# A change to a kernel

A Trainium2 kernel in raw Bass for eight cores. Each change is traced through the code before it is run; then its result is given, and at the end why.

## The inputs

From the reference program:

~~~python
D_MODEL = 1024
BATCH = 8
SEQ = 2048
DEPTH = 2
HEAD_DIM = 64
CONV_CH = D_MODEL // 4
LRU_WIDTH = D_MODEL // 4
LRU_HEADS = LRU_WIDTH // HEAD_DIM
ATT_WIDTH = D_MODEL // 2
ATT_HEADS = ATT_WIDTH // HEAD_DIM
D_MIX = CONV_CH + LRU_WIDTH + ATT_WIDTH
D_IN_PROJ = 2 * CONV_CH + 2 * LRU_WIDTH + 3 * ATT_WIDTH
IN_SPLITS = (CONV_CH, 2 * CONV_CH, 2 * CONV_CH + LRU_WIDTH, 2 * CONV_CH + 2 * LRU_WIDTH,
             2 * CONV_CH + 2 * LRU_WIDTH + ATT_WIDTH, 2 * CONV_CH + 2 * LRU_WIDTH + 2 * ATT_WIDTH)
CONV_KERNEL = 31
LRU_CONV_KERNEL = 4
LRU_C = 8.0
DILATED_PATTERNS = ((128, 1), (512, 4), (2048, 16))
ROPE_THETA = 10000.0
N_MEM = 256
MEM_HEADS = 4
MEM_HEAD_DIM = D_MODEL // MEM_HEADS
D_FF = 2816
FFN_CONV_KERNEL = 3
EPS = 1e-6
def setup_inputs(seed: int = 0) -> dict:
    key = jax.random.key(seed)
    ks = iter(jax.random.split(key, 40))
    L = DEPTH
    f32 = jnp.float32
    def nrm(shape, fan_in):
        return jax.random.normal(next(ks), shape, f32) * (fan_in ** -0.5)
    def gain(shape):
        return 1.0 + 0.05 * jax.random.normal(next(ks), shape, f32)
    def bias(shape):
        return 0.02 * jax.random.normal(next(ks), shape, f32)
    x = jax.random.normal(next(ks), (BATCH, SEQ, D_MODEL), f32)
    mem = jax.random.normal(next(ks), (BATCH, N_MEM, D_MODEL), f32)
    u = jax.random.uniform(next(ks), (L, LRU_WIDTH), f32, 0.9, 0.999)
    a0 = u ** (1.0 / LRU_C)
    lru_lambda = jnp.log(a0) - jnp.log1p(-a0)
    blk = LRU_WIDTH // LRU_HEADS
    return {
        "x": x,
        "mem": mem,
        "g_mix_pre": gain((L, D_MODEL)),
        "w_in": nrm((L, D_MODEL, D_IN_PROJ), D_MODEL),
        "conv_w": nrm((L, CONV_KERNEL, CONV_CH), CONV_KERNEL),
        "conv_b": bias((L, CONV_CH)),
        "conv_ln_g": gain((L, CONV_CH)),
        "conv_ln_b": bias((L, CONV_CH)),
        "lru_conv_w": nrm((L, LRU_CONV_KERNEL, LRU_WIDTH), LRU_CONV_KERNEL),
        "lru_conv_b": bias((L, LRU_WIDTH)),
        "lru_w_a": nrm((L, LRU_HEADS, blk, blk), blk),
        "lru_b_a": bias((L, LRU_WIDTH)),
        "lru_w_i": nrm((L, LRU_HEADS, blk, blk), blk),
        "lru_b_i": bias((L, LRU_WIDTH)),
        "lru_lambda": lru_lambda,
        "w_out": nrm((L, D_MIX, D_MODEL), D_MIX),
        "g_mix_post": gain((L, D_MODEL)),
        "g_mem_pre": gain((L, D_MODEL)),
        "g_mem_kv": gain((L, D_MODEL)),
        "w_mem_q": nrm((L, D_MODEL, D_MODEL), D_MODEL),
        "w_mem_kv": nrm((L, D_MODEL, 2 * D_MODEL), D_MODEL),
        "w_mem_o": nrm((L, D_MODEL, D_MODEL), D_MODEL),
        "g_mem_post": gain((L, D_MODEL)),
        "g_ffn_pre": gain((L, D_MODEL)),
        "w_up": nrm((L, D_MODEL, 2 * D_FF), D_MODEL),
        "ffn_conv_w": nrm((L, FFN_CONV_KERNEL, 2 * D_FF), FFN_CONV_KERNEL),
        "ffn_conv_b": bias((L, 2 * D_FF)),
        "w_down": nrm((L, D_FF, D_MODEL), D_FF),
        "g_ffn_post": gain((L, D_MODEL)),
    }
~~~

## The kernel

This version passes the check below. Parts that the changes do not touch are left out, as marked.

~~~python
import contextlib
import numpy as np
import concourse.bass as bass
import concourse.mybir as mybir
from concourse.bass_utils import run_bass_kernel_spmd
F32 = mybir.dt.float32
BF16 = mybir.dt.bfloat16
AF = mybir.ActivationFunctionType
ALU = mybir.AluOpType
S = 2048
D = 1024
NL = 2
TB = 512
# ... lines 14 to 17 left out
HT = 1024
# ... lines 19 to 23 left out
for _n, _w in [("g_mix_pre", 8), ("g_mix_post", 8), ("g_mem_pre", 8), ("g_mem_kv", 8), ("g_mem_post", 8),
               ("g_ffn_pre", 8), ("g_ffn_post", 8), ("conv_w", 64), ("conv_b", 2), ("conv_ln_g", 2),
               ("conv_ln_b", 2), ("lru_conv_w", 8), ("lru_conv_b", 2), ("lru_b_a", 2), ("lru_b_i", 2),
               ("lru_lambda", 2), ("ffn_conv_w", 132), ("ffn_conv_b", 44)]:
    PC[_n] = _o
# ... lines 29 to 35 stand in the diff
              "den", "pn", "am", "bm", "wk0", "wk1", "wk2", "wk3", "wq0", "wq1", "wo0", "wo1", "ug", "halo", "tap", "gelu", "fix", "g", "wd0", "wd1", "wd2", "out"]
def tbs(tb):
    return slice(tb * TB, (tb + 1) * TB)
def hts(h):
    return slice(h * HT, (h + 1) * HT)
class Book:
# ... lines 42 to 48 left out
    def hit(self, sem, *events, by=1):
        self.count[sem] += by
        for e in events:
            self.spot[e] = (sem, self.count[sem])
        return self.handles[sem], by
    def due(self, engine, *events):
        args = []
        for e in events:
            if self.past is None:
                continue
            sem, value = self.past.spot[e]
            if self.seen.get((engine, sem), 0) < value:
                self.seen[(engine, sem)] = value
                args.append((self.handles[sem], value))
        return args
    def open_tile(self, tile, banks=1, hold=False, at=None):
        b = self.next_bank if at is None else at
        while at is None and b % banks or any(b + i in self.held for i in range(banks)):
            b = (b + 1) % 8
        self.next_bank = (b + banks) % 8
        emptied = []
        for i in range(b, b + banks):
            if i in self.in_bank and ("emptied", self.in_bank[i]) not in emptied:
                emptied.append(("emptied", self.in_bank[i]))
            self.in_bank[i] = tile
            if hold:
                self.held[i] = tile
        self.bank_of[tile] = b
        return b, emptied
    def close_tile(self, tile):
        self.held = {b: t for b, t in self.held.items() if t != tile}
# ... lines 80 to 87 left out
    def slot(self, ring, key):
        return (self if self.past is None else self.past).slot_of.get((ring, key), 0)
class Weave:
# ... lines 91 to 99 left out
    def tick(self):
        for one in list(self.sides):
            if one[1] > 0:
                one[1] -= 1
            else:
                one[1] = one[2] - 1
                self.step(one)
# ... lines 107 to 109 left out
                self.step(one)
class Weights:
    def __init__(self):
# ... lines 113 to 119 stand in the diff
                self.order += [("up", l, h, gc, which) for gc in range(NGC) for which in range(2)]
        self.index = {w: n for n, w in enumerate(self.order)}
        self.asked = 0
    def slot(self, w):
        return self.index[w] % 4
def program(nc, bk, wts, dr, sb, psum):
    ps = [psum[:, b * TB:(b + 1) * TB] for b in range(8)]
    XH, HH, PAR, MSK, MEAN, IDENT, CST = (sb[n] for n in ("XH", "HH", "PAR", "MSK", "MEAN", "IDENT", "CST"))
    SQY, SQX, RS, WS = (sb[n] for n in ("SQY", "SQX", "RS", "WS"))
    WV, VS, GW, CSN, RT, QT, KT, VR, PP, P2, OS, R2, CA = (
        sb[n] for n in ("WV", "VS", "GW", "CSN", "RT", "QT", "KT", "VR", "PP", "P2", "OS", "R2", "CA"))
    UPB, STG, X4, TAPS, EYE, SGT, AC, BG, BX = (sb[n] for n in ("UPB", "STG", "X4", "TAPS", "EYE", "SGT", "AC", "BG", "BX"))
    UBS, US, T1S, T2S, T3S = (sb[n] for n in ("UBS", "US", "T1S", "T2S", "T3S"))
    SQ = SQY.rearrange("p a t -> p (a t)").rearrange("p (a t) -> p a t", a=4)
    MT, MN, KM, VM, AM, BM, PM, DN, WK, WQ, WO = (sb[n] for n in ("MT", "MN", "KM", "VM", "AM", "BM", "PM", "DN", "WK", "WQ", "WO"))
    G, WD, GT, UU, YFX, FIX = (sb[n] for n in ("G", "WD", "GT", "UU", "YFX", "FIX"))
    YFH = [HH[h].rearrange("p c t -> p (c t)").bitcast(F32).rearrange("p (c t) -> p c t", c=4) for h in range(2)]
    EPSAP, ONEAP = CST[:, 0:1], CST[:, 1:2]
    def par(l, name, i=0):
        c = PC[name] + i
        return PAR[:, l, c:c + 1]
# ... lines 141 to 154 left out
    def pe_stat_y(pe, nm):
        tile = ("norm", nm)
        b, emptied = bk.open_tile(tile, 2, hold=True)
        for c in range(8):
# ... lines 159 to 162 left out
            mm.then_inc(*bk.hit("full", ("sq_used", nm, c), *([("full", tile)] if c == 7 else [])))
            yield
        bk.close_tile(tile)
    def pe_stat_x(pe, nm):
        tile = ("norm", nm)
        b, emptied = bk.open_tile(tile, 2, hold=True)
        for c in range(8):
            for tq in range(2):
                for w in bk.due("pe", ("consts",), ("sq", nm, c, tq), *(emptied if c == 0 else [])):
                    pe.wait_ge(*w)
                pe.matmul(ps[b + tq], MEAN, SQX[:, bk.slot("sqx", (nm, c, tq)), :], start=c == 0, stop=c == 7).then_inc(
                    *bk.hit("full", ("sq_used", nm, c, tq), *([("full", tile)] if c == 7 and tq == 1 else [])))
            yield
        bk.close_tile(tile)
    def act_root(act, nm, width=HT):
        tile = ("norm", nm)
        b = bk.bank(tile)
        slot, prev = bk.take("rs", 2, nm)
        for w in bk.due("act", ("consts",), ("full", tile), *[("rs_used", key) for key in prev]):
            act.wait_ge(*w)
        act.activation(out=RS[:, slot, 0:width], in_=psum[:, b * TB:b * TB + width], func=AF.Ln, bias=EPSAP, scale=1.0).then_inc(
            *bk.hit("rs", ("rs_ln", nm), ("emptied", tile)))
        for w in bk.due("act", ("rs_ln", nm)):
            act.wait_ge(*w)
        act.activation(out=RS[:, slot, 0:width], in_=RS[:, slot, 0:width], func=AF.Exp, scale=-0.5).then_inc(
            *bk.hit("rs", ("rs", nm)))
    def act_root_side(act, nm):
        act_root(act, nm)
        yield
    def act_pre(act, nm):
        l, kind, h = nm
# ... lines 194 to 201 stand in the diff
                    *bk.hit("sq", ("sq", nm, c, tq)))
# ... lines 203 to 220 stand in the diff
        return [("full", ("cs", l, h, 3, 1))] if kind == "ffn_pre" else []
    def dve_pre(dve, nm):
        l, kind, h = nm
        for c in range(8):
            for w in bk.due("dve", ("rs", nm), x_made(nm, c), *h_free(nm)):
                dve.wait_ge(*w)
            dve.scalar_tensor_tensor(out=HH[h][:, c, :], in0=XH[h][:, c, :], scalar=par(l, "g_" + kind, c),
                                     in1=RS[:, bk.slot("rs", nm), :], op0=ALU.mult, op1=ALU.mult).then_inc(
                *bk.hit("h", ("h", l, kind, c, h), *([("rs_used", nm)] if c == 7 else [])))
            yield
    def dve_post(dve, nm, src):
        l, kind, h = nm
        def scale(c):
            for w in bk.due("dve", ("rs", nm), ("y", l, kind, h, c)):
                dve.wait_ge(*w)
            dve.scalar_tensor_tensor(out=src(h, c), in0=src(h, c), scalar=par(l, "g_" + kind, c), in1=RS[:, bk.slot("rs", nm), :],
                                     op0=ALU.mult, op1=ALU.mult).then_inc(
                *bk.hit("ynorm", ("ynorm", nm, c), *([("rs_used", nm)] if c == 7 else [])))
        scale(0)
        for c in range(8):
# ... lines 241 to 244 left out
            dve.tensor_tensor(out=XH[h][:, c, :], in0=XH[h][:, c, :], in1=src(h, c), op=ALU.add).then_inc(
                *bk.hit("x", ("x", nm, c), ("y_used", l, kind, h, c)))
            yield
    def run(side):
        for _ in side:
            pass
# ... lines 251 to 253 left out
    def by(side, n):
# ... lines 255 to 258 left out
        b, emptied = bk.open_tile(tile)
        s = wts.slot(w)
        for kc in range(8):
# ... lines 262 to 264 left out
        mm.then_inc(*bk.hit("full", ("full", tile), *([("w_used", w)] if used else [])))
    def pe_half(pe, tile, w, rhs, events):
        b, emptied = bk.open_tile(tile, 2)
        s = wts.slot(w)
        for tq in range(2):
# ... lines 270 to 273 left out
        mm.then_inc(*bk.hit("full", ("full", tile), ("w_used", w)))
# ... lines 275 to 281 left out
    def pool_feed(pool, last):
        while wts.asked <= min(last, len(wts.order) - 1):
            n = wts.asked
            w = wts.order[n]
            for x in bk.due("pool", *([("w_used", wts.order[n - 4])] if n >= 4 else [])):
                pool.wait_ge(*x)
            pool.dma_start(out=WS[:, n % 4, :, :], in_=w_source(w)).then_inc(*bk.hit("ws%d" % (n % 4), ("w", w), by=16))
            wts.asked += 1
# ... lines 290 to 295 stand in the diff
            pe_half(pe, ("y", l, kind, h, oc), (wname, l, h, oc), lambda kc, tq: src(kc)[:, tbs(2 * h + tq)], lambda kc: mixed_made(l, h, kc))
            weave.tick()
    def act_y(act, l, kind, h, oc, dst, before):
        tile = ("y", l, kind, h, oc)
        nm = (l, kind, h)
        slot, prev = bk.take("sqy", 2, (nm, oc))
        for w in bk.due("act", ("full", tile), *[("sq_used", *key) for key in prev]):
            act.wait_ge(*w)
        act.activation(out=SQY[:, slot, :], in_=pair(bk.bank(tile)), func=AF.Square).then_inc(*bk.hit("sq", ("sq", nm, oc)))
# ... lines 305 to 307 left out
    def act_proj_out(act, weave, l, kind, h, free):
        for oc in range(8):
            act_y(act, l, kind, h, oc, yt, free(oc))
            weave.tick()
# ... lines 312 to 328 stand in the diff
            if h and i == 2:
                pe_gates(pe, l, 1)
        for ch in range(2):
# ... lines 332 to 337 left out
    def pe_tiles(pe, l, h, some):
        for name, ch, w in some:
            for tq in range(2):
                tb = 2 * h + tq
                pe_proj(pe, (name, l, ch, tb), ("in", l, h, w), h_rhs(tb), h_events(l, "mix_pre", tb), used=tq == 1)
    def pe_v(pe, l, blk):
        tile = ("v", l, blk)
        h, i = blk // 8, blk % 8
        b, emptied = bk.open_tile(tile)
        for kc in range(8):
            for w in bk.due("pe", *((("wv", l), *emptied) if kc == 0 else ()), ("h", l, "mix_pre", kc, h)):
                pe.wait_ge(*w)
            mm = pe.matmul(ps[b], HH[h][:, kc, 128 * i:128 * i + 128], WV[:, kc, :], start=kc == 0, stop=kc == 7)
# ... lines 351 to 357 stand in the diff
        for i in range(8):
            if i % 4 == 0:
                act_b(act, l, h, i // 4)
# ... lines 361 to 364 left out
            blk = 8 * h + i
# ... lines 366 to 368 left out
            act.copy(out=VS[:, blk % 2, :, :].rearrange("p a c -> p (a c)"), in_=ps[bk.bank(tile)]).then_inc(
# ... lines 370 to 379 left out
            act.dma_start(out=dr["vd"][:, 128 * blk:128 * blk + 128, :].rearrange("a t c -> t a c"), in_=VS[:, blk % 2, :, :]).then_inc(
                *bk.hit("vd%d" % (blk % 2), ("v_out", l, blk), by=16))
        for ch in range(2):
            for tq in range(2):
                tb = 2 * h + tq
                tile = ("a_gate", l, ch, tb)
                before = [("glu", l, *glu_at(4 * h + 2 * ch + tq - 2))] if 4 * h + 2 * ch + tq >= 2 else []
                for w in bk.due("act", ("full", tile), *stored(l, 0), *before):
                    act.wait_ge(*w)
                act.activation(out=SGT[:, tq, :], in_=ps[bk.bank(tile)], func=AF.Sigmoid).then_inc(
# ... lines 390 to 392 left out
    def act_b(act, l, h, ch):
        for tq in range(2):
            tb = 2 * h + tq
            tile = ("b_x", l, ch, tb)
            for w in bk.due("act", ("full", tile), *stored(l, 0)):
                act.wait_ge(*w)
            act.copy(out=BX[:, ch, 4 + tb * TB:4 + (tb + 1) * TB], in_=ps[bk.bank(tile)]).then_inc(
                *bk.hit("bx", ("bx", l, ch, tb), ("emptied", tile)))
        for tq in range(2):
            tb = 2 * h + tq
            tile = ("b_gate", l, ch, tb)
            for w in bk.due("act", ("full", tile)):
                act.wait_ge(*w)
            act.activation(out=BG[:, ch, tbs(tb)], in_=ps[bk.bank(tile)], func=AF.Gelu_apprx_tanh).then_inc(
                *bk.hit("bg", ("bg", l, ch, tb), ("emptied", tile)))
    def glu_at(n):
        return (n % 4) // 2, 2 * (n // 4) + n % 2
    def stored(l, h):
# ... lines 411 to 424 stand in the diff
                weave.tick()
                if h:
                    dve_lru(dve, l, 2 * i + qk)
# ... lines 428 to 430 left out
        if h == 0:
# ... lines 432 to 434 left out
            dve.memset(UPB[:, :, 0:32], 0.0).then_inc(*bk.hit("glu", ("upad", l)))
            dve.memset(BX[:, :, 0:4], 0.0).then_inc(*bk.hit("glu", ("bpad", l)))
        for ch in range(2):
            for tq in range(2):
# ... lines 439 to 442 left out
                dve.tensor_tensor(out=UPB[:, ch, 32 + tb * TB:32 + (tb + 1) * TB], in0=ps[bk.bank(tile)], in1=SGT[:, tq, :],
                                  op=ALU.mult).then_inc(*bk.hit("glu", ("glu", l, ch, tb), ("emptied", tile)))
# ... lines 445 to 465 left out
    def dve_taps(dve, l):
# ... lines 467 to 469 left out
        for ch in range(2):
            c0 = PC["conv_w"] + 32 * ch
            taps = PAR[:, l, c0:c0 + 32].unsqueeze(2).to_broadcast([128, 32, 32])
            eye = EYE.unsqueeze(1).to_broadcast([128, 32, 32])
            dve.tensor_tensor(out=TAPS[ch].rearrange("p c a j -> p (c a) j"), in0=eye, in1=taps, op=ALU.mult).then_inc(
                *bk.hit("diag", ("diag", l, ch)))
    def rotation(h, g, tq, qk):
        n = 4 * (2 * g + tq) // 2 + qk
        return n, n % 4
    def moved(l, h):
        return [("moved", l, h, n) for n in range(8)]
    def dve_rope(dve, l, h, g, tq, qk):
        tb = 2 * h + tq
        n, slot = rotation(h, g, tq, qk)
        for i, (ab, cs) in enumerate(((0, 0), (1, 1), (0, 1), (1, 0))):
            tile = ("rope", l, g, tb, qk, ab)
            for w in bk.due("dve", ("full", tile), ("csn", l, tb), *([("rot", l, h, n - 1, i // 2)] if n else [])):
                dve.wait_ge(*w)
            dve.tensor_tensor(out=RT[:, i, :], in0=ps[bk.bank(tile)], in1=CSN[:, tq, cs, :], op=ALU.mult).then_inc(
                *bk.hit("rope", ("rope", l, h, n, i), *([("emptied", tile)] if i >= 2 else [])))
        for ab in range(2):
            before = [("moved", l, h, n - 4)] if n >= 4 else [("h", l, "mix_pre", 7, 1), *stored(l, h)] if h else stored(l, h)
            for w in bk.due("dve", ("rope", l, h, n, 2 * ab + 1), *before):
                dve.wait_ge(*w)
            dve.tensor_tensor(out=STG[h][:, slot, ab, :], in0=RT[:, 2 * ab, :], in1=RT[:, 2 * ab + 1, :],
                              op=(ALU.subtract, ALU.add)[ab]).then_inc(*bk.hit("rot", ("rot", l, h, n, ab)))
    def pool_project(pool, l):
# ... lines 497 to 503 stand in the diff
        for a in range(4):
            pool.dma_start(out=GW[:, a, :], in_=dr["gw"][l, a]).then_inc(*bk.hit("gw", ("gw", l), by=16))
        pool_feed(pool, wts.index[("in", l, 1, 4)])
        for w in bk.due("pool", ("sq_used", (l, "mix_pre", 1), 7, 1)):
            pool.wait_ge(*w)
        pool.dma_start(out=MSK.rearrange("p a t -> p (a t)"), in_=dr["msk"]).then_inc(*bk.hit("masks", ("masks", l), by=16))
        pool_feed(pool, wts.index[("in", l, 1, 9)])
        pool_ub(pool, l, 0)
        pool_feed(pool, wts.index[("in", l, 1, 11)])
        pool_a2(pool, l, 0)
        pool_feed(pool, wts.index[("in", l, 1, 15)])
        pool_ub(pool, l, 1)
        pool_feed(pool, wts.index[("in", l, 1, 1)])
# ... lines 517 to 524 stand in the diff
            else:
                before = [("y_used", l - 1, "ffn_post", 0, 7)] if l else []
            for w in bk.due("sp", *before):
                sp.wait_ge(*w)
# ... lines 529 to 535 stand in the diff
                    *bk.hit("xin4", *[("x_in", 1, i) for i in range(4)], by=16))
        if h:
            for n in range(3):
                sp_taps(sp, l, n)
        for i, (g, tq) in enumerate(GROUPS):
            for qk in range(2):
                n, slot = rotation(h, g, tq, qk)
                for w in bk.due("sp", ("rot", l, h, n, 0), ("rot", l, h, n, 1)):
                    sp.wait_ge(*w)
                for hd in range(4):
                    for ab in range(2):
                        at = 64 * (hd % 2) + 32 * ab
                        sp.dma_start(out=(QT, KT)[qk][at:at + 32, 2 * g + hd // 2, tbs(2 * h + tq)],
                                     in_=STG[h][32 * hd:32 * hd + 32, slot, ab, :]).then_inc(*bk.hit("mv%d" % slot, ("moved", l, h, n), by=16))
                blk = 8 * h + 2 * i + qk
                if l and h == 0:
                    sp_store_x(sp, l, 1, blk)
    def sp_store_x(sp, l, h, c):
        for w in bk.due("sp", ("x", (l - 1, "ffn_post", h), c)):
            sp.wait_ge(*w)
        sp.dma_start(out=dr["xd"][h, c], in_=XH[h][:, c, :]).then_inc(*bk.hit("xst%d" % h, ("x_stored", l, h), by=16))
# ... lines 557 to 561 left out
    def unit_parts(u):
# ... lines 563 to 565 left out
        if pat == 0:
            i0 = 4 * m + 2 * i
            blk = [slice(128 * n, 128 * n + 128) for n in range(i0 - 1, i0 + 2)]
# ... lines 569 to 596 left out
        b, emptied = bk.open_tile(tile, 2, at=2 * (t % 2))
# ... lines 598 to 607 left out
        mm.then_inc(*bk.hit("full", ("full", tile)))
# ... lines 609 to 646 left out
        mm.then_inc(*bk.hit("full", ("pv_done", l, u), *([("full", tile), ("full", sums)] if t in LAST else []),
                            *([("v_used", l, p, pat)] if m == 3 and i == 1 else [])))
    def pe_beside(pe, l, t):
        for tb in range(NTB):
# ... lines 651 to 677 left out
            mm.then_inc(*bk.hit("full", ("full", tile)))
    def pe_ln(pe, l, tb, kind):
        tile = (kind, l, tb)
        b, emptied = bk.open_tile(tile, at=7)
# ... lines 682 to 685 left out
        mm.then_inc(*bk.hit("full", ("full", tile)))
# ... lines 687 to 697 left out
            mm.then_inc(*bk.hit("full", ("full", tile), *([("lru_full", l, it)] if a else [])))
    def pe_gate(pe, l, it, n):
        ch, hf = it_at(it)
        a, tq = n // 2, n % 2
        tile = ("lru", l, it, n)
        b, emptied = bk.open_tile(tile, at=6)
        for w in bk.due("pe", *emptied, ("gw", l), ("ub", l, it)):
            pe.wait_ge(*w)
        pe.matmul(ps[6], GW[:, 2 * a + ch, :], UBS[hf][:, tbs(tq)], start=True, stop=True).then_inc(
            *bk.hit("full", ("full", tile), *([("lru_full", l, it)] if n == 3 else [])))
    def act_mix(act, l):
        for t in range(NU + 8):
            if t < NU:
# ... lines 711 to 713 left out
                dst, before = p_tile(l, u)
# ... lines 715 to 721 left out
    def act_den(act, l, p, m):
# ... lines 723 to 726 left out
        act.activation(out=R2[:, n % 2, :], in_=ps[5], func=AF.Ln, scale=float(D)).then_inc(*bk.hit("rinv", ("r_ln", l, p, m), ("emptied", tile)))
# ... lines 728 to 731 left out
        for tb in range(NTB):
# ... lines 733 to 762 left out
    def act_conv(act, l, tb, ch):
# ... lines 764 to 766 left out
        act.activation(out=AC[tb % 2][:, ch, :], in_=ps[6 + ch], func=AF.Identity, bias=par(l, "conv_b", ch), scale=1.0).then_inc(
            *bk.hit("conv", ("conv", l, ch, tb), ("emptied", tile)))
    def act_ln_log(act, l, tb):
        tile = ("norm", l, tb)
        for w in bk.due("act", ("full", tile), *([("scaled", l, 1, tb - 2)] if tb >= 2 else [])):
            act.wait_ge(*w)
        act.activation(out=RS[:, tb % 2, 0:TB], in_=ps[7], func=AF.Ln, bias=EPSAP, scale=D / 256.0).then_inc(
            *bk.hit("rs", ("ln_ln", l, tb), ("emptied", tile)))
    def act_ln_root(act, l, tb):
        for w in bk.due("act", ("ln_ln", l, tb)):
            act.wait_ge(*w)
        act.activation(out=RS[:, tb % 2, 0:TB], in_=RS[:, tb % 2, 0:TB], func=AF.Exp, scale=-0.5).then_inc(*bk.hit("rs", ("ln_rs", l, tb)))
    def act_silu_e(act, l, tb, ch):
        for w in bk.due("act", ("scaled", l, ch, tb), ("lam", l), *([("cat", l, ch, tb - 1)] if tb else [])):
            act.wait_ge(*w)
        act.activation(out=RS[:, ch, TB:HT], in_=AC[tb % 2][:, ch, :], func=AF.Exp, bias=CST[:, 14 + ch:15 + ch], scale=CST[:, 12 + ch:13 + ch]).then_inc(
# ... lines 783 to 793 left out
    def act_lambda(act, l):
        for w in bk.due("act", ("par",), ("consts",)):
            act.wait_ge(*w)
        act.activation(out=CST[:, 4:6], in_=PAR[:, l, PC["lru_lambda"]:PC["lru_lambda"] + 2], func=AF.Exp, scale=-1.0).then_inc(
            *bk.hit("lam", ("lam_e", l)))
        for w in bk.due("act", ("lam_e", l)):
            act.wait_ge(*w)
        act.activation(out=CST[:, 4:6], in_=CST[:, 4:6], func=AF.Ln, bias=ONEAP, scale=1.0).then_inc(*bk.hit("lam", ("lam_l", l)))
    def act_gates(act, l, it):
        ch, hf = it_at(it)
        for a in range(2):
            tile = ("lru", l, it, a)
            for w in bk.due("act", ("full", tile), ("lam", l), *([("lru_out", l, 0)] if it else [])):
                act.wait_ge(*w)
            act.activation(out=(T1S, T3S)[a][hf], in_=pair(bk.bank(tile)), func=AF.Exp, bias=CST[:, 8 + 2 * a + ch:9 + 2 * a + ch], scale=-1.0).then_inc(
                *bk.hit("gate", ("gate_e", l, it, a), ("emptied", tile)))
        act_gate_ln(act, l, it, 0)
        act_gate_exp(act, l, it)
        act_decay(act, l, it)
        act_gate_ln(act, l, it, 1)
    def act_gate(act, l, it, n):
        ch, hf = it_at(it)
        a, tq = n // 2, n % 2
# ... lines 817 to 819 left out
        act.activation(out=(T1S, T3S)[a][hf][:, tbs(tq)], in_=ps[6], func=AF.Exp, bias=CST[:, 8 + 2 * a + ch:9 + 2 * a + ch], scale=-1.0).then_inc(
# ... lines 821 to 846 left out
    def pool_ub(pool, l, it):
        before = [("lru_full", l, it - 1)] if it % 2 else [("full", ("norm", (l - 1, "ffn_post", 1)))] if it == 0 and l else []
# ... lines 849 to 851 left out
    def pool_a2(pool, l, it):
# ... lines 853 to 855 left out
        pool.tensor_tensor(out=T1S[hf], in0=T2S[hf], in1=T2S[hf], op=ALU.mult).then_inc(*bk.hit("a2", ("a2", l, it)))
    def pool_mix(pool, l):
        for t in range(NU + 8):
            for tb in range(NTB):
# ... lines 860 to 862 left out
                if k in (9, 17):
# ... lines 864 to 866 left out
                    pool.tensor_copy(out=SQ[:, ch, :], in_=AC[tb % 2][:, ch, :]).then_inc(*bk.hit("sqp", ("mean_in", l, ch, tb)))
                if k == 17 + 2 * tb and tb % 2 == 0:
                    pool_a2(pool, l, 2 + tb // 2)
                if k == 20:
                    for ch in range(2):
# ... lines 872 to 874 left out
                        pool.tensor_tensor(out=SQ[:, 2 + ch, :], in0=a, in1=a, op=ALU.mult).then_inc(*bk.hit("sqp", ("norm_in", l, ch, tb)))
    def dve_mix(dve, l):
        for t in range(NU + 8):
            if 1 <= t <= NU:
                dve_mask(dve, l, t - 1)
            if t - LAG in LAST:
# ... lines 881 to 885 left out
                dve.tensor_copy(out=OS[:, n % 2, :], in_=ps[4]).then_inc(
                    *bk.hit("o_out", ("o_out", l, p, m), ("emptied", tile)))
            if t - LAG - 1 in LAST:
# ... lines 889 to 892 left out
                dve.tensor_tensor(out=QT[:, p, tbs(m)], in0=OS[:, n % 2, :], in1=R2[:, n % 2, :], op=ALU.mult).then_inc(
# ... lines 894 to 903 left out
    def dve_lambda(dve, l):
# ... lines 905 to 909 left out
        dve.tensor_scalar(out=CST[:, 4:6], in0=CST[:, 4:6], scalar1=-8.0, scalar2=None, op0=ALU.mult, op1=ALU.bypass).then_inc(
            *bk.hit("lamv", ("lam", l)))
    def dve_beside(dve, l, t):
        for tb in range(NTB):
# ... lines 914 to 920 left out
            if k in (25, 26):
# ... lines 922 to 924 left out
                dve.tensor_tensor(out=AC[tb % 2][:, ch, :], in0=AC[tb % 2][:, ch, :], in1=RS[:, tb % 2, 0:TB], op=ALU.mult).then_inc(
                    *bk.hit("ln", ("scaled", l, ch, tb)))
            if k in (29, 30):
# ... lines 928 to 930 left out
                dve.tensor_scalar(out=AC[tb % 2][:, ch, :], in0=AC[tb % 2][:, ch, :], scalar1=par(l, "conv_ln_g", ch),
                                  scalar2=par(l, "conv_ln_b", ch), op0=ALU.mult, op1=ALU.add).then_inc(*bk.hit("ln", ("z", l, ch, tb)))
            if k in (31, 32):
# ... lines 934 to 936 left out
                dve.tensor_tensor(out=CA[:, ch, tbs(tb)], in0=AC[tb % 2][:, ch, :], in1=RS[:, ch, TB:HT], op=ALU.mult).then_inc(
# ... lines 938 to 940 left out
        for tb in range(NTB):
# ... lines 942 to 944 left out
    def dve_tap(dve, l, it, j):
# ... lines 946 to 948 left out
        if j == 0:
            if it % 2:
                before = [("ub", l, it - 1), ("biu", l, it - 1)]
            elif hf:
                before = [*stored(l, 1), *moved(l, 1)]
            else:
                before = [("y_used", l - 1, "ffn_post", 1, 7)] if l else []
            for w in bk.due("dve", ("bpad", l), *[("bx", l, ch, tb) for tb in range(2 * hf + 2)], *before):
                dve.wait_ge(*w)
            dve.tensor_scalar(out=u, in0=src, scalar1=par(l, "lru_conv_w", 4 * ch), scalar2=par(l, "lru_conv_b", ch),
                              op0=ALU.mult, op1=ALU.add).then_inc(*bk.hit("u", ("u", l, it, 0)))
        else:
            for w in bk.due("dve", ("u", l, it, j - 1)):
                dve.wait_ge(*w)
            dve.scalar_tensor_tensor(out=u, in0=src, scalar=par(l, "lru_conv_w", 4 * ch + j), in1=u, op0=ALU.mult, op1=ALU.add).then_inc(
                *bk.hit("u", ("u", l, it, j)))
    def dve_recur(dve, l, it, n):
# ... lines 966 to 968 left out
        if n == 0:
            for w in bk.due("dve", ("b_ln", l, it), ("gate_l", l, it, 1)):
                dve.wait_ge(*w)
            dve.scalar_tensor_tensor(out=t3, in0=t1, scalar=0.5, in1=t3, op0=ALU.mult, op1=ALU.subtract).then_inc(*bk.hit("lru", ("share_ln", l, it)))
# ... lines 973 to 997 left out
        for h, c, before in ([(0, c, [("u", l, 3, 3), *[("x4", l, n) for n in (5, 6, 7)]]) for c in range(6)] + [(0, 6, [("cat", l, 1, 2)])] + [(1, c, [("lru_out", l, 3)]) for c in range(4)]
                             + [(0, 7, [("full", ("conv", l, 1, 3))])] + [(1, c, [("full", ("conv", l, 1, 3))]) for c in range(4, 8)]):
# ... lines 1000 to 1003 left out
    def sp_taps(sp, l, n):
        tb, ch = n // 2, n % 2
        before = [("full", ("conv", l, ch_, tb_)) for tb_, ch_ in [((n - 3) // 2, (n - 3) % 2)] if n >= 3]
# ... lines 1007 to 1014 left out
    def sp_values(sp, l, n):
        p, pat = n // 3, (2, 0, 1)[n % 3]
        slot, prev = bk.take("vr", 5, (p, pat)) if l == 0 else (bk.slot("vr", (p, pat)), [((n - 5) // 3, (2, 0, 1)[(n - 5) % 3])] if n >= 5 else [])
        before = [("v_used", l, *key) for key in prev]
# ... lines 1019 to 1032 left out
        sp.dma_start(out=dst.rearrange("p (m r) c -> p m r c", m=4) if pat == 1 else dst, in_=src).then_inc(
            *bk.hit("vr%d" % slot, ("v_in", l, p, pat), by=16))
    def pe_kv_stat(pe, l):
        nm = (l, "kv", 0)
        b, emptied = bk.open_tile(("norm", nm), hold=True)
# ... lines 1038 to 1044 left out
                    bk.close_tile(("norm", nm))
# ... lines 1046 to 1054 left out
        b, emptied = bk.open_tile(tile)
# ... lines 1056 to 1061 left out
        mm.then_inc(*bk.hit("full", ("full", tile)))
    def pe_a(pe, l, hd, d):
        tile = ("am", l, hd, d)
        b, emptied = bk.open_tile(tile, 2)
# ... lines 1066 to 1071 left out
        mm.then_inc(*bk.hit("full", ("full", tile), *([("w_used", ("mq", l, j)) for j in (2 * hd, 2 * hd + 1)] if d else [])))
    def pe_b(pe, l, hd, kt):
        tile = ("bm", l, 2 * hd + kt)
        b, emptied = bk.open_tile(tile, 2)
# ... lines 1076 to 1081 left out
        mm.then_inc(*bk.hit("full", ("full", tile), *([("w_used", ("mo", l, j)) for j in (2 * hd, 2 * hd + 1)] if kt else [])))
# ... lines 1083 to 1092 left out
            mm.then_inc(*bk.hit("full", ("full", tile)))
# ... lines 1094 to 1096 left out
        b, emptied = bk.open_tile(tile, 2)
# ... lines 1098 to 1102 left out
        mm.then_inc(*bk.hit("full", ("full", tile)))
    def pe_s(pe, weave, l, h):
        for hd in range(4):
# ... lines 1106 to 1109 left out
        for tq in range(2):
# ... lines 1111 to 1140 left out
    def act_kv_norm(act, l):
        nm = (l, "kv", 0)
        for c in range(8):
            slot, prev = bk.take("sqx", 4, (nm, c))
# ... lines 1145 to 1158 left out
            *bk.hit(name, (name, l, i), ("emptied", tile)))
# ... lines 1160 to 1171 left out
        for hd in range(4):
# ... lines 1173 to 1192 left out
        nm = (l, "kv", 0)
# ... lines 1194 to 1253 left out
            mm.then_inc(*bk.hit("full", ("wd_used", l, n), *([("full", tile)] if part else [])))
# ... lines 1255 to 1324 left out
    def pool_wd(pool, l, n):
        oc, part = DOWN[n % len(DOWN)]
        if n == 0:
            before = [("full", ("y", l, "mem_post", 1, 7))]
        else:
            before = [("wd_used", l, n - 3)] if n >= 3 else []
# ... lines 1331 to 1334 left out
    def pool_product(pool, l, h, gc):
        before = []
        if gc == 0:
            before = [("full", ("y", l, "ffn_post", 0, 7))] if h else []
# ... lines 1339 to 1355 left out
    with nc.Block() as block:
# ... lines 1357 to 1457 left out
        def _(dve):
# ... lines 1459 to 1463 left out
            dve.memset(MEAN, 1.0 / D).then_inc(*bk.hit("consts", ("consts",)))
# ... lines 1465 to 1502 left out
                for h in range(2):
                    pool_ffn(pool, l, h)
        @block.sync
# ... lines 1506 to 1514 stand in the diff
                for h in range(2):
                    sp_project(sp, l, h)
                sp_mix(sp, l)
            for h in range(2):
                for c in range(8):
                    for w in bk.due("sp", ("x", (NL - 1, "ffn_post", h), c)):
                        sp.wait_ge(*w)
                    sp.dma_start(out=dr["outT"][c * 128:(c + 1) * 128, hts(h)], in_=XH[h][:, c, :]).then_inc(*bk.hit("out", ("out",), by=16))
            sp.wait_ge(bk.handles["out"], 16 * 16)
def sbuf_map(nc):
    base = -(-nc.sbuf_base // 64) * 64
    t = {}
    def put(name, shape, dtype, offset):
        n = int(np.prod(shape[1:])) * (4 if dtype == F32 else 2)
        t[name] = nc.alloc_sbuf_tensor_at(name, shape, dtype, offset=offset)[:]
        return offset + n
    o = base
    xa = base
    xb = put("XA", [128, 8, HT], F32, xa)
    ha = put("XB", [128, 8, HT], F32, xb)
    o = put("HA", [128, 8, HT], BF16, ha)
    o = put("HB", [128, 8, HT], BF16, o)
    t["XH"], t["HH"] = [t["XA"], t["XB"]], [t["HA"], t["HB"]]
# ... lines 1538 to 1573 left out
    o = put("RT", [128, 4, TB], F32, o)
    o = put("VS", [128, 2, 4, 128], BF16, o)
    o = put("IDENT", [128, 128], BF16, o)
    o = put("GW", [128, 4, 128], BF16, o)
    p = o
    for name in ("U", "T1", "T2", "T3"):
        p = put(name + "a", [128, HT], F32, p)
    for name in ("UB", "U", "T1", "T2", "T3"):
        t[name + "S"] = [t[name + "a"], t[name + "b"]]
    o = put("OS", [128, 2, TB], F32, o)
    o = put("R2", [128, 2, TB], F32, o)
    o = put("AC1", [128, 2, TB], F32, o + 2 * TB * 4)
    put("EYE", [128, 32], BF16, z + 86272)
    t["AC"] = [t["AC0"], t["AC1"]]
# ... lines 1588 to 1607 left out
def build_once(past):
    nc = bass.Bass("TRN2", target_bir_lowering=False)
    dr = {}
    for name, shape in (("xT", [D, S]), ("memT", [D, NMEM]), ("par", [NL, 128, NPAR]), ("w_in", [NL, W_IN_EXT // 128, 128, 8, 128]),
# ... lines 1612 to 1615 left out
        dr[name] = nc.dram_tensor(name, shape, F32, kind="ExternalInput").ap()
    dr["vd"] = nc.dram_tensor("vd", [4, S, 128], BF16).ap()
    dr["xd"] = nc.dram_tensor("xd", [2, 8, 128, HT], F32).ap()
    dr["outT"] = nc.dram_tensor("outT", [D, S], F32, kind="ExternalOutput").ap()
    with contextlib.ExitStack() as es:
        sb = sbuf_map(nc)
        psum = es.enter_context(nc.psum_tensor("psum", [128, 8 * TB], F32))
        handles = {s: es.enter_context(nc.semaphore("s_" + s)) for s in SEMAPHORES}
        bk = Book(handles, past)
# ... lines 1625 to 1644 left out
def _prep_shared(inp):
# ... lines 1646 to 1655 left out
    par = np.zeros((NL, 128, NPAR), np.float32)
# ... lines 1657 to 1683 left out
        "par": par, "w_in": tile_w(w_in_ext), "gw": gw, "w_out": tile_w(f(inp["w_out"])), "w_mq": np.ascontiguousarray(f(inp["w_mem_q"]).transpose(0, 2, 1)).reshape(NL, 8, 128, 8, 128),
# ... lines 1685 to 1702 left out
~~~

## The check

Each version is built for the chip and then run in the instruction-level simulator with its race detector on. The run must end, and the outputs must be finite and agree with the reference within bounds. A version can fail by a data race, a semaphore race, a deadlock, NaN or inf, wrong values, a read of memory that it has not written, or a refusal by the build. The simulator fills memory that was never written with NaN and refuses most reads of bytes that still belong to an earlier tile. The race detector takes semaphore waits and drains, with what follows from them, as order. Queue order serves between TensorE's matmuls and transposes, except in the row-tile case below; on another engine it does not order a compute instruction's write after an earlier compute instruction's read, whatever the distance. It also counts as data races, when nothing orders them, two engines on one PSUM bank and 32-partition quadrant, reads included; two matmuls from different row tiles of one tiling mode into one bank and quadrant; and two Pool instructions in which different Q7 cores both read or both write the same 16 partitions, the cores being counted from each operand's start partition. A wait on an engine's compute instruction covers its earlier compute instructions. Most reads of SBUF or PSUM bytes last written under another tensor's name are refused, padding included.

## Change 1, to the kernel above

~~~diff
--- before.py
+++ after.py
@@ -29,7 +29,7 @@
     _o += _w
 NPAR = -(-_o // 8) * 8
 W_IN_EXT = 2560
-SEMAPHORES = ["setup_sp", "setup_pool", "masks", "xin0", "xin1", "xin2", "xin3", "xin4", "sqv", "xst0", "xst1", "xre0", "xre1", "consts", "full", "sq", "rs", "h", "x",
+SEMAPHORES = ["setup_sp", "setup_pool", "masks", "xin0", "xin1", "xin2", "xin3", "xin4", "xin5", "xin6", "xin7", "xin8", "sqv", "xst0", "xst1", "xre0", "xre1", "consts", "full", "sq", "rs", "h", "x",
               "y", "ynorm", "ws0", "ws1", "ws2", "ws3", "wv", "gw", "csn0", "csn1", "rope", "rot", "mv0", "mv1", "mv2", "mv3", "xf0", "xf1", "xf2", "vs", "vd0", "vd1",
               "vr0", "vr1", "vr2", "vr3", "vr4", "pexp", "pmask", "o_out", "rinv", "attn", "diag", "glu_s", "glu", "conv", "ln", "silu",
               "bx", "bg", "lam", "lamv", "u", "ub", "gate", "decay", "beta", "a2", "sqp", "lru", "memx", "memn", "km", "vm", "pm",
@@ -113,7 +113,8 @@
         self.order = []
         for l in range(NL):
             for h in range(2):
-                self.order += [("in", l, h, i) for i in (4, 6, 8, 9, 10, 11, 5, 7, 12, 13, 14, 15, 2, 0, 3, 1)]
+                start = (8, 9, 10, 11, 4, 6) if l == 0 and h == 0 else (4, 6, 8, 9, 10, 11)
+                self.order += [("in", l, h, i) for i in start + (5, 7, 12, 13, 14, 15, 2, 0, 3, 1)]
             self.order += [("out", l, h, oc) for h in range(2) for oc in range(8)]
             self.order += [("mq", l, j) for j in range(4)] + [("mo", l, j) for j in range(4)]
             for h in range(2):
@@ -194,8 +195,6 @@
         for c in range(8):
             for tq in range(2):
                 slot, prev = bk.take("sqx", 4, (nm, c, tq))
-                if nm == FIRST and tq:
-                    continue
                 for w in bk.due("act", x_made(nm, c), *[("sq_used", *key) for key in prev]):
                     act.wait_ge(*w)
                 act.activation(out=SQX[:, slot, :], in_=XH[h][:, c, tbs(tq)], func=AF.Square).then_inc(
@@ -203,18 +202,43 @@
             yield
         act_root(act, nm)
         yield
-    FIRST = (0, "mix_pre", 0)
-    def dve_first(dve):
+    FIRSTQ = [(0, "mix_pre", 0, tq) for tq in range(2)]
+    def pe_first_stat(pe, tq):
+        nm = FIRSTQ[tq]
+        tile = ("norm", nm)
+        b, emptied = bk.open_tile(tile, hold=True)
         for c in range(8):
-            for w in bk.due("dve", x_made(FIRST, c), *([("sq_used", FIRST, c - 2, 1)] if c >= 2 else [])):
-                dve.wait_ge(*w)
-            x = XH[0][:, c, tbs(1)]
-            dve.tensor_tensor(out=SQX[:, bk.slot("sqx", (FIRST, c, 1)), :], in0=x, in1=x, op=ALU.mult).then_inc(
-                *bk.hit("sqv", ("sq", FIRST, c, 1)))
+            for w in bk.due("pe", ("consts",), ("sq", nm, c), *(emptied if c == 0 else [])):
+                pe.wait_ge(*w)
+            pe.matmul(ps[b], MEAN, SQX[:, 2 * tq + c % 2, :], start=c == 0, stop=c == 7).then_inc(
+                *bk.hit("full", ("sq_used", nm, c), *([("full", tile)] if c == 7 else [])))
+        bk.close_tile(tile)
+    def act_first(act, tq):
+        nm = FIRSTQ[tq]
+        for c in range(0, 8, 2):
+            for w in bk.due("act", ("x_in", 0, tq, c // 2), *([("sq_used", nm, c - 2)] if c else [])):
+                act.wait_ge(*w)
+            act.activation(out=SQX[:, 2 * tq, :], in_=XH[0][:, c, tbs(tq)], func=AF.Square).then_inc(*bk.hit("sq", ("sq", nm, c)))
+        act_root(act, nm, TB)
+    def dve_first(dve, tq):
+        nm = FIRSTQ[tq]
+        for c in range(1, 8, 2):
+            for w in bk.due("dve", ("x_in", 0, tq, c // 2), *([("sq_used", nm, c - 2)] if c > 1 else [])):
+                dve.wait_ge(*w)
+            x = XH[0][:, c, tbs(tq)]
+            dve.tensor_tensor(out=SQX[:, 2 * tq + 1, :], in0=x, in1=x, op=ALU.mult).then_inc(*bk.hit("sqv", ("sq", nm, c)))
+    def dve_first_pre(dve, tq):
+        nm = FIRSTQ[tq]
+        for c in range(8):
+            for w in bk.due("dve", ("rs", nm), ("x_in", 0, tq, c // 2)):
+                dve.wait_ge(*w)
+            dve.scalar_tensor_tensor(out=HH[0][:, c, tbs(tq)], in0=XH[0][:, c, tbs(tq)], scalar=par(0, "g_mix_pre", c),
+                                     in1=RS[:, bk.slot("rs", nm), 0:TB], op0=ALU.mult, op1=ALU.mult).then_inc(
+                *bk.hit("h", ("hq", c, tq), *([("h", 0, "mix_pre", c, 0)] if tq else []), *([("rs_used", nm)] if c == 7 else [])))
     def x_made(nm, c):
         l, kind, h = nm
         if kind == "mix_pre":
-            return ("x_in", h, c // 2) if l == 0 else ("x", (l - 1, "ffn_post", h), c)
+            return ("x_in", 1, c // 2) if l == 0 else ("x", (l - 1, "ffn_post", h), c)
         return ("x", (l, {"mem_pre": "mix_post", "ffn_pre": "mem_post"}[kind], h), c)
     def h_free(nm):
         l, kind, h = nm
@@ -290,6 +314,8 @@
     def h_rhs(tb):
         return lambda kc: HH[tb // 2][:, kc, tbs(tb % 2)]
     def h_events(l, kind, tb):
+        if l == 0 and kind == "mix_pre" and tb < 2:
+            return lambda kc: [("hq", kc, tb)]
         return lambda kc: [("h", l, kind, kc, tb // 2)]
     def pe_proj_out(pe, weave, l, wname, kind, h, src):
         for oc in range(8):
@@ -312,17 +338,27 @@
     GROUPS = [(g, tq) for g in range(2) for tq in range(2)]
     def pe_project(pe, weave, l, h):
         if l == 0 and h == 0:
-            run(pe_stat_x(pe, (l, "mix_pre", 0)))
+            pe_first_stat(pe, 0)
         if h == 0:
             weave.add(by(pe_stat_x(pe, (l, "mix_pre", 1)), 2), 2)
         for i, (g, tq) in enumerate(GROUPS):
-            if tq == 0:
+            first = l == 0 and h == 0 and g == 0
+            if tq == 0 and not first:
                 pe_tiles(pe, l, h, (("b_x", g, 4 + g), ("b_gate", g, 6 + g)))
+            if first and tq:
+                pe_first_stat(pe, 1)
             if h and i == 0:
                 pe_gates(pe, l, 0)
             tb = 2 * h + tq
             for j in range(4):
                 pe_proj(pe, ("rope", l, g, tb, j // 2, j % 2), ("in", l, h, 8 + 4 * g + j), h_rhs(tb), h_events(l, "mix_pre", tb), used=tq == 1)
+            if first:
+                if tq:
+                    pe_tiles(pe, l, h, (("b_x", g, 4 + g), ("b_gate", g, 6 + g)))
+                    for blk in range(4):
+                        pe_v(pe, l, blk)
+                        weave.tick()
+                continue
             for j in range(2):
                 pe_v(pe, l, 8 * h + 2 * i + j)
                 weave.tick()
@@ -351,7 +387,8 @@
         mm.then_inc(*bk.hit("full", ("full", tile)))
     def act_project(act, weave, l, h):
         if l == 0 and h == 0:
-            run(act_pre(act, (l, "mix_pre", 0)))
+            for tq in range(2):
+                act_first(act, tq)
         if h == 0:
             act_lambda(act, l)
             weave.add(by(act_pre(act, (l, "mix_pre", 1)), 2), 1)
@@ -411,14 +448,18 @@
         return [("x_stored", l, h)] if l else [("h", 0, "mix_pre", 7, h)]
     def dve_project(dve, weave, l, h):
         if l == 0 and h == 0:
-            dve_first(dve)
-            run(dve_pre(dve, (l, "mix_pre", 0)))
+            dve_first(dve, 0)
+            dve_first_pre(dve, 0)
         elif h == 0:
             post = dve_post(dve, (l - 1, "ffn_post", 1), yf)
             some(post, 2)
             weave.add(by(post, 2))
         for i, (g, tq) in enumerate(GROUPS):
             for qk in range(2):
+                if l == 0 and h == 0 and i == 0 and qk:
+                    dve_first(dve, 1)
+                if l == 0 and h == 0 and i == 1 and qk == 0:
+                    dve_first_pre(dve, 1)
                 if h == 0 and (i, qk) == (2, 1):
                     weave.add(by(dve_pre(dve, (l, "mix_pre", 1)), 3))
                 dve_rope(dve, l, h, g, tq, qk)
@@ -497,7 +538,10 @@
         if l:
             for w in bk.due("pool", ("full", ("y", l - 1, "ffn_post", 1, 7))):
                 pool.wait_ge(*w)
-        pool_feed(pool, wts.index[("in", l, 0, 4)] + 3)
+        pool_feed(pool, wts.index[("in", l, 0, 4 if l else 8)] + 3)
+        if l == 0:
+            for w in bk.due("pool", *[("x_in", 0, 1, i) for i in range(4)]):
+                pool.wait_ge(*w)
         pool.dma_start(out=WV.rearrange("p k (a c) -> p k a c", a=4), in_=dr["w_in"][l, 16:20].rearrange("a p k c -> p k a c")).then_inc(
             *bk.hit("wv", ("wv", l), by=16))
         pool.dma_start(out=EYE, in_=dr["ident"][:, 128:160]).then_inc(*bk.hit("setup_pool", ("ident", l), by=16))
@@ -517,8 +561,14 @@
         pool_a2(pool, l, 1)
         pool_feed(pool, wts.index[("in", l, 1, 1)] + 4)
         pool_mix(pool, l)
+    def sp_first(sp, tq):
+        for c in range(8):
+            sp.dma_start(out=XH[0][:, c, tbs(tq)], in_=dr["xT"][c * 128:(c + 1) * 128, tbs(tq)]).then_inc(
+                *bk.hit("xin%d" % (5 * tq + c // 2), ("x_in", 0, tq, c // 2), by=16))
     def sp_project(sp, l, h):
         for tq in range(2):
+            if l == 0 and h == 0 and tq:
+                sp_first(sp, 1)
             tb = 2 * h + tq
             if h:
                 before = [("rope", l, 0, rotation(0, 1, tq, 1)[0], 3)]
@@ -529,7 +579,7 @@
             for i, name in enumerate(("cos", "sin")):
                 sp.dma_start(out=CSN[:, tq, i, :], in_=dr[name][:, tbs(tb)]).then_inc(*bk.hit("csn%d" % tq, ("csn", l, tb), by=16))
         if l == 0 and h == 0:
-            for w in bk.due("sp", ("w", ("in", 0, 0, 8))):
+            for w in bk.due("sp", ("w", ("in", 0, 0, 6))):
                 sp.wait_ge(*w)
             for c in range(8):
                 sp.dma_start(out=XH[1][:, c, :], in_=dr["xT"][c * 128:(c + 1) * 128, hts(1)]).then_inc(
@@ -1506,9 +1556,7 @@
         def _(sp):
             for l in range(NL):
                 sp.dma_start(out=PAR[:, l, :], in_=dr["par"][l]).then_inc(*bk.hit("setup_sp", ("par",), by=16))
-            for c in range(8):
-                sp.dma_start(out=XH[0][:, c, :], in_=dr["xT"][c * 128:(c + 1) * 128, hts(0)]).then_inc(
-                    *bk.hit("xin%d" % (c // 2), ("x_in", 0, c // 2), by=16))
+            sp_first(sp, 0)
             for l in range(NL):
                 for c in range(8 if l else 0):
                     sp_store_x(sp, l, 0, c)
~~~

### Trace

1. The hunks in diff order.
   - SEMAPHORES gains xin5 to xin8.
   - Weights.order starts with 8, 9, 10, 11, 4, 6 for l=0, h=0; WS slots follow the index mod 4.
   - act_pre loses its FIRST skip. New FIRSTQ, pe_first_stat, act_first, dve_first(tq) and dve_first_pre(tq) touch SQX slots 0 to 3, RS, HH[0], one PSUM bank each, and increment semaphores sq, sqv, full, rs and h.
   - h_events returns ("hq", kc, tb) for l=0, tb<2.
   - pe_project reorders statistics, rope, b tiles and v blocks for g=0.
   - act_project calls act_first twice.
   - dve_project splits the first norm: half 0 before the loop, dve_first(1) before the rope of (i=0, qk=1), dve_first_pre(1) before the rope of (i=1, qk=0).
   - pool_project changes the feed index and waits for the second half of x before loading WV.
   - sp_first splits the x load; sp_project calls it for tq=1; the XH[1] load waits for weight 6; the opening load becomes sp_first(0).

2. The x load semaphores. `"xin%d" % (5 * tq + c // 2)` gives xin0 to xin3 for half 0 and xin5 to xin8 for half 1; xin4 stays with XH[1]. Each takes two DMAs of 16, so an event stands at 32, the full count of both. A wait for 32 cannot pass early, since both DMAs on that semaphore must have added their 16. All four new names are in SEMAPHORES. This closes.

3. SQX for half 0. ACT writes slot 0 at c=0, 2, 4, 6; DVE writes slot 1 at c=1, 3, 5, 7. From the second write on, each waits for ("sq_used", nm, c-2), which the matmul reading that slot sets on full. PE reads `SQX[:, 2 * tq + c % 2, :]`, so c=0 reads slot 0, c=3 slot 1, c=7 slot 1. Half 1 uses slots 2 and 3. Writers and reader agree.

4. Does a later act_pre for (0, "mix_pre", 1) overwrite SQX unguarded, since the new code bypasses bk.take? Its first four slots may have no previous key. ACT, however, has already waited in act_root for ("full", tile) of both halves, set by the c=7 matmul. The Trainium skill's tensor page says matmuls start and complete in program order, so all eight reads are done, and the DVE writes precede them. This closes.

5. RS. take("rs", 2, ·) gives the two halves the two slots, and the next norm waits for ("rs_used", FIRSTQ[0]), set at c=7 of dve_first_pre(0). The width is TB=512 for both write and read, and the Ln reads one bank, `b * TB:b * TB + width`. The operand shapes match.

6. PSUM at the start: the norm of half 0 takes bank 0, the four rope tiles of tb=0 take banks 1 to 4, and the norm of half 1 takes bank 5. None has an earlier owner to wait for. Rope j=0 needs ("hq", kc, 0), whose counts on h are 1 to 8 from dve_first_pre(0). So PE reaches the first rope tiles without trouble.

7. Counts on h. dve_first_pre(0) increments h eight times: ("hq", 0, 0) at 1, ("hq", 7, 0) at 8. dve_first_pre(1) increments it eight more: ("hq", 0, 1) at 9 and, through `*([("h", 0, "mix_pre", c, 0)] if tq else [])`, ("h", 0, "mix_pre", 7, 0) at 16. Nothing else hits h before these in the printed lines.

8. The DVE queue for l=0, h=0 reads: dve_first(0), dve_first_pre(0), rope (0, 0), dve_first(1), rope (0, 1), dve_first_pre(1), rope (1, 0). What does the first rope wait for? rotation(0, 0, 0, 0) gives n = 0. The first loop waits for its full tiles and csn; `sp_first(sp, 0)` and the tq=0 tables are issued without a dependence on DVE, so those waits pass. It computes four products into RT.

9. The second loop of dve_rope has `before = [("moved", l, h, n - 4)] if n >= 4 else [("h", l, "mix_pre", 7, 1), *stored(l, h)] if h else stored(l, h)`. With n=0 and h=0 this is stored(0, 0), and its printed return is `[("x_stored", l, h)] if l else [("h", 0, "mix_pre", 7, h)]`. The event is therefore ("h", 0, "mix_pre", 7, 0), at value 16 of h by step 7.

10. Could due drop that wait? It is dropped only when `seen` for (dve, h) is already 16 or more. The earlier DVE waits of this path name x_in, sq_used, rs, full, csn and rope; none is on h. The wait for h >= 16 is emitted on DVE, with h standing at 8.

11. Who raises h from 8 to 16? Only dve_first_pre(1), which stands behind the waiting instruction on the same engine. The Trainium skill's PSUM page describes VectorE's queue as strict FIFO, so dve_first_pre(1) cannot pass the wait. In the old order all eight h increments preceded the loop, which made this wait harmless.

12. Can another engine release it? ACT at act_first(1) writes c=0 and then needs ("sq_used", FIRSTQ[1], 0); PE grants that and then stands at c=1, which needs DVE's dve_first(1), also behind the wait. SP, after its loads, waits for ("rot", 0, 0, 0, 0), which the blocked instruction itself would signal. Nothing adds to h, so the wait never ends.

13. The remaining places. x_made with ("x_in", 1, c // 2) matches SP's events `("x_in", 1, i)`. The pool's wait for ("x_in", 0, 1, i) depends on SP only. Weight order and PE order both begin 8 to 11, then 4, 6, so WS slots are released in sequence. The new DVE square has two SBUF inputs at the same partitions.

14. Weighing: no data race or unwritten read was found before the first rope. The wait of step 9 is certain on every schedule, since it asks DVE for an increment that DVE itself has yet to issue. The forecast is a run that stalls at the first STG write, with DVE at h = 8 waiting for 16.

Verdict before the run: it deadlocks (chance of passing: 3 in 100).

### Result

The version deadlocked.

~~~text
DeadlockException: Deadlock detected!
simulate(): machine quiescent with 5 timeline(s) still parked — deadlock:
  Core 0: DVE waits for an instruction of its own.
  Core 0: DVE is stuck at I-17385 (EventSemaphore, just before kernel.py:535): s_h (Sem121) is 8 and must be >= 16. DVE I-17411 (TensorScalarPtr, kernel.py:235) would add 1, but comes 26 instructions after this wait, on the same engine; 95 more instructions would add to it.
  Core 0: PE is stuck at I-175 (EventSemaphore, just before kernel.py:213): s_sqv (Sem112) is 4 and must be >= 5. DVE I-17390 (TensorTensor, kernel.py:229) would add 1, but comes 5 instructions after I-17385, where DVE is stuck; 3 more instructions would add to it.
  Core 0: ACT is stuck at I-14493 (EventSemaphore, just before kernel.py:221): s_full (Sem118) is 13 and must be >= 15. PE I-176 (Matmult, kernel.py:213) would add 1, but comes 1 instruction after I-175, where PE is stuck; 1202 more instructions would add to it.
  Core 0: SP is stuck at I-21319 (EventSemaphore, just before kernel.py:585): s_ws1 (Sem126) is 16 and must be >= 32. PL I-20203 (DMACopy, kernel.py:312) would add 16, but comes 3 instructions after I-20200, where PL is stuck; 70 more instructions would add to it.
  Core 0: PL is stuck at I-20200 (EventSemaphore, just before kernel.py:312): s_full (Sem118) is 13 and must be >= 21. PE I-176 (Matmult, kernel.py:213) would add 1, but comes 1 instruction after I-175, where PE is stuck; 1202 more instructions would add to it.
~~~

## Trying a fix

Steps 8 to 12 found this fault: the message's DVE wait for s_h >= 16, with s_h at 8, is step 9's stored(0, 0) before the first STG write. A repair must issue all eight dve_first_pre(1) increments before that write, keeping the wait, since STG[0] likely overlies XH[0].

~~~diff
--- before.py
+++ after.py
@@ -449,6 +449,7 @@
     def dve_project(dve, weave, l, h):
         if l == 0 and h == 0:
-            dve_first(dve, 0)
-            dve_first_pre(dve, 0)
+            for tq in range(2):
+                dve_first(dve, tq)
+                dve_first_pre(dve, tq)
         elif h == 0:
             post = dve_post(dve, (l - 1, "ffn_post", 1), yf)
@@ -457,8 +458,4 @@
         for i, (g, tq) in enumerate(GROUPS):
             for qk in range(2):
-                if l == 0 and h == 0 and i == 0 and qk:
-                    dve_first(dve, 1)
-                if l == 0 and h == 0 and i == 1 and qk == 0:
-                    dve_first_pre(dve, 1)
                 if h == 0 and (i, qk) == (2, 1):
                     weave.add(by(dve_pre(dve, (l, "mix_pre", 1)), 3))
~~~

DVE now brings s_h to 16 before its first rope. PE can still compute the rope tiles of tb=0 in banks 1 to 4 after half 0, then take bank 5 for pe_first_stat(1) without needing DVE to empty anything, so no new circle appears. The h counts keep their values. The risk is a second fault behind the deadlock, in the rotated banks, the woven norm of half 1 or a left-out line; the bank order was recounted without finding one. Chance of passing: 82 in 100.

The patched version passed the check.

The run confirms that DVE's wait before the first `STG[0]` write was the fault and that no further fault stood behind it; the patched version was not run on a chip. The patch cures it: the wait stays and its source now comes first. It gives up the first rotation on DVE ahead of half 1's squares and the second ahead of half 1's scaling, though PE may still start the rope tiles of tb=0. The sentence of the try that a repair must issue all eight increments before that write holds only while the wait and the place of `STG[0]` are kept. Why `STG[0]` needs the wait is a guess at left-out lines of the map.

## Why change 1 failed

Where one engine both waits for an event and makes it, every increment that the wait needs from that engine must stand ahead of the wait in its queue. In the old order `dve_pre` for half 0 of x ran to its end before the loop over `GROUPS`, so the wait before the first write to `STG[0]` could be met. Change 1 let `*([("h", 0, "mix_pre", c, 0)] if tq else [])` place the event in the second half and moved that half behind the wait.

A chip would hang too: the VectorE queue is strict FIFO by the Trainium skill's PSUM page, and the code's wait precedes its only source (not run).

The trace in hindsight. The forecast of a deadlock was right. Steps 7 to 11 decided it.

Step 12 is false about SP: the message has SP on s_ws1 16 against 32, which is the wait for weight 6 (index 5, the second load of slot 1) ahead of the XH[1] loads, so SP had not finished its loads and never reached the wait for rot. Pool would load that weight, and Pool waits for PE.

What step 12 says of ACT is true but stops short. Counted, s_full reaches 8 with half 0's norm, 12 with four rope tiles, 13 with half 1's c=0 matmul and would reach 15 with its c=2 matmul. The write of c=2 waits for 13 and the write of c=4 for 15, so ACT had written c=0 and c=2 and stood before c=4. Pool stood at s_full 21: half 1's norm would bring 20, and the first rope tile of tb=1, the last use of weight 8, would bring 21.

The patched version kept the waits and bank order, and passed with the second half's norm moved ahead of the first rope.

To carry over. When the work that completes an event is moved later, as when a norm is split and its old event goes to the second half, list every wait that still names that event. Check that none stands ahead of that work on the engine that produces it, nor on another engine ahead of something that this work needs.
